# A change to a kernel

A Trainium2 kernel in raw Bass. Each change is traced through the code before it is run; then its result is given, and at the end why.

## The inputs

From the reference program:

~~~python
D_MODEL = 1024
BATCH = 1
SEQ = 512
DEPTH = 1
HEAD_DIM = 64
ROPE_DIM = HEAD_DIM // 4
ROPE_THETA = 500000.0
NORM_EPS = 1e-6
D_FF = 2816
NSA_HEADS = 8
NSA_KV_GROUPS = 2
NSA_HPG = NSA_HEADS // NSA_KV_GROUPS
CMP_BLOCK = 32
CMP_STRIDE = 16
CMP_HIDDEN = 2 * HEAD_DIM
SLC_BLOCK = 64
SLC_TOPN = 16
WIN = 512
Q_BLOCK = 128
FORCE = 1e9
DIL_PAIRS = ((128, 1), (512, 4), (2048, 16))
DIL_GROUPS = len(DIL_PAIRS)
DIL_HEADS = 4
DIL_BLOCK = 128
NSA_Q = NSA_HEADS * HEAD_DIM
NSA_KV = NSA_KV_GROUPS * HEAD_DIM
DIL_W = DIL_HEADS * HEAD_DIM
IN_SIZES = (NSA_Q, 6 * NSA_KV, 3 * NSA_HEADS, 3 * DIL_GROUPS * DIL_W, 2 * D_MODEL)
N_IN = sum(IN_SIZES)
NEG = -1e30
kernel_name = "hybrid_nsa_dilated_macaron_block"
_drawn_inputs = setup_inputs
def setup_inputs(seed: int = 0) -> dict:
    key = jax.random.key(seed)
    ks = jax.random.split(key, 20)
    f32 = jnp.float32
    def w(k, shape, fan_in):
        return jax.random.normal(k, shape, f32) * fan_in ** -0.5
    def gain(k, shape):
        return 1.0 + 0.02 * jax.random.normal(k, shape, f32)
    x = jax.random.normal(ks[0], (BATCH, SEQ, D_MODEL), f32)
    offset = jax.random.randint(ks[1], (BATCH, 1), 0, 4096, dtype=jnp.int32)
    positions = (offset + jnp.arange(SEQ, dtype=jnp.int32)[None, :]).astype(jnp.int32)
    return {
        "x": x,
        "positions": positions,
        "norm_ffn1": gain(ks[2], (DEPTH, D_MODEL)),
        "ffn1_w_in": w(ks[3], (DEPTH, D_MODEL, 2 * D_FF), D_MODEL),
        "ffn1_w_out": w(ks[4], (DEPTH, D_FF, D_MODEL), D_FF),
        "norm_mix": gain(ks[5], (DEPTH, D_MODEL)),
        "w_in": w(ks[6], (DEPTH, D_MODEL, N_IN), D_MODEL),
        "cmp_pos": 0.02 * jax.random.normal(ks[7], (DEPTH, 2, CMP_BLOCK, HEAD_DIM), f32),
        "cmp_w1": w(ks[8], (DEPTH, 2, CMP_BLOCK * HEAD_DIM, CMP_HIDDEN), CMP_BLOCK * HEAD_DIM),
        "cmp_w2": w(ks[9], (DEPTH, 2, CMP_HIDDEN, HEAD_DIM), CMP_HIDDEN),
        "w_branch_nsa": w(ks[10], (DEPTH, NSA_Q, D_MODEL), NSA_Q),
        "w_branch_dil": w(ks[11], (DEPTH, DIL_W, D_MODEL), DIL_W),
        "w_out": w(ks[12], (DEPTH, D_MODEL, D_MODEL), D_MODEL),
        "norm_ffn2": gain(ks[13], (DEPTH, D_MODEL)),
        "ffn2_w_in": w(ks[14], (DEPTH, D_MODEL, 2 * D_FF), D_MODEL),
        "ffn2_w_out": w(ks[15], (DEPTH, D_FF, D_MODEL), D_FF),
        "norm_final": gain(ks[16], (D_MODEL,)),
    }
def setup_inputs(seed=0):
    import zlib
    import numpy as np
    out = dict(_drawn_inputs(seed))
    spreads = {}
    factors = {'norm_ffn1': 6.455,
     'norm_mix': 8.0,
     'cmp_pos': 37.616,
     'norm_ffn2': 18.692,
     'norm_final': 8.163}
    for name, (base, spread) in spreads.items():
        noise = np.random.default_rng([zlib.crc32(name.encode()), seed]).standard_normal(out[name].shape)
        drawn = base * np.exp(spread * noise) if base else spread * noise
        out[name] = __import__('jax').numpy.asarray(drawn.astype(out[name].dtype))
    for name, factor in factors.items():
        out[name] = (out[name] * factor).astype(out[name].dtype)
    return out
~~~

## The kernel

This version passes the check below. Parts that the changes do not touch are left out, as marked.

~~~python
from contextlib import ExitStack
import numpy as np
import concourse.bass as bass
from concourse import mybir
ALU = mybir.AluOpType
ACT = mybir.ActivationFunctionType
AX = mybir.AxisListType
F32 = mybir.dt.float32
F32R = mybir.dt.float32r
BF16 = mybir.dt.bfloat16
I32 = mybir.dt.int32
P = 128
T = 512
D = 1024
FF = 2816
TT = T // P
KD = D // P
FT = FF // P
HALF = FT // 2
DH = 64
HPG = 4
NCMP = 31
NC = 32
KCOL = 512
GCOL = KCOL + 6 * P
DCOL = GCOL + 24
DW = 3 * 256
MCOL = DCOL + 3 * DW
SCALE = DH ** -0.5
EPS = 1e-6
BIG = 2.0 ** 100
THETA = 500000.0
TWO_PI = (6.28125, 0.0019350051879882812, 3.0199159819e-07)
MAGIC = 12582912.0
CLS = 4
BAND = T + CLS - 1
SLOT = 16 * P
NG = 24
VCOL = 2 * P + NG
# ... lines 40 to 55 left out
    for qt in range(TT):
# ... lines 57 to 61 left out
def build(nc, x, positions, norm_ffn1, ffn1_w_in, ffn1_w_out, norm_mix, w_in, cmp_pos, cmp_w1, cmp_w2,
# ... lines 63 to 65 left out
    with outer:
        def sem(name):
            return outer.enter_context(nc.semaphore(name))
        def sb(name, shape, dt=F32, scope=outer):
            return scope.enter_context(nc.sbuf_tensor(name, shape, dt))
# ... lines 71 to 91 left out
        ident = const[:, 0:P]
# ... lines 93 to 101 left out
        with ExitStack() as scope:
            pool = sb("pool", [P, 16, T], F32, scope)
            v_nsa = sb("v_nsa", [P, TT, 2, P], F32, scope)
            v_dil = sb("v_dil", [P, TT, 3, 256], F32, scope)
            k_cmp = sb("k_cmp", [P, P], F32, scope)
            v_cmp = sb("v_cmp", [NC, 2, DH], F32, scope)
            probs = sb("probs", [P, 2, 2 * T], F32, scope)
            probs_t = sb("probs_t", [P, 2, 2 * T], F32, scope)
            gates = sb("gates", [P, TT, 24], F32, scope)
            stat = sb("stat", [P, 2, 4, 4], F32, scope)
            mask = sb("mask", [P, 4 * P + BAND], BF16, scope)
            w2 = sb("w2", [P, 2, DH], F32, scope)
            hid = sb("hid", [DH, 2, P], F32, scope)
# ... lines 115 to 122 left out
        ident_b = mask[:, 0:P]
        causal_b = mask[:, P:2 * P]
        class_b = mask[:, 2 * P:3 * P]
        band_b = mask[:, 4 * P:4 * P + BAND]
        cmp_b = mask[:, 3 * P:4 * P]
        def of_class(t, r):
            return t.rearrange("p (i r) -> p r i", r=CLS)[:, r, :]
        ps = outer.enter_context(nc.psum_tensor("ps", [P, 8, T], F32))
        def ktiles(w):
            return w.rearrange("(k p) c -> p k c", p=P)
        win = ktiles(w_in[0])
        MU = []
        def columns(cols, c):
            MU.append((c * len(cols) * KD, [((i * KD * c, KD, c), win[:, :, at:at + c])
                                            for i, at in enumerate(cols)], True))
            return len(MU) - 1
        U_CTOK = columns([KCOL, KCOL + P], P)
        U_K = columns([KCOL + 2 * P, KCOL + 4 * P], P)
        MU.append((KD * VCOL, [((0, KD, VCOL), win[:, :, at:at + c], 0, to)
                               for at, c, to in ((KCOL + 3 * P, P, 0), (KCOL + 5 * P, P, P), (GCOL, NG, 2 * P))], True))
        U_V = len(MU) - 1
        U_Q = []
# ... lines 145 to 149 left out
        U_VD = [columns([DCOL + 2 * DW + g * 256, DCOL + 2 * DW + g * 256 + P], P) for g in range(3)]
        U_QK = [[columns([DCOL + g * 256 + hp * P, DCOL + DW + g * 256 + hp * P], P) for g in range(3)]
# ... lines 152 to 154 left out
        U_GM, U_BR = {}, {}
        def gate_unit(m):
            if m < KD:
                U_GM[m] = columns([MCOL + m * P, MCOL + D + m * P], P)
        gate_unit(0)
        gate_unit(1)
        for mm in range(KD // 2):
# ... lines 162 to 168 left out
        U_WO = []
        for mm in range(KD // 2):
# ... lines 171 to 173 left out
        FU = FT + 2 * KD
        MIX0 = FU
        FFN2 = MIX0 + len(MU)
        N_UNITS = FFN2 + FU
        landed_at = []
        total = [0, 0]
# ... lines 180 to 229 left out
        scores_psum = sem("scores_in_psum")
        bias_ready = sem("minus_max_ready")
        exp_ready = sem("exp_ready")
        factor_ready = sem("factor_ready")
        scaled_ready = sem("probs_scaled")
        trans_psum = sem("probs_t_in_psum")
        pt_act = sem("probs_t_copied_by_scalar")
        pt_dve = sem("probs_t_copied_by_vector")
        pv_psum = sem("pv_in_psum")
# ... lines 239 to 253 left out
        fin_dve = sem("final_by_vector")
        ITEMS = []
        for hh in range(HPG):
            for g in range(2):
                ITEMS.append(("cmp", hh, g))
                ITEMS += [("nsa", hh, g, qt) for qt in range(TT)]
        N_NSA = len(ITEMS)
        for hp in range(2):
            for hl in range(2):
                ITEMS += [("dil", hp, hl, r) for r in range(CLS)]
        def ends_pair(n):
            if n < N_NSA:
                return n // 10 if n % 10 == 9 else None
            return 4 + (n - N_NSA) // 8 if (n - N_NSA) % 8 == 7 else None
        Q_ROPE, Q_RAW, KS, KW = 0, 4, 8, 9
        QD = [10, 0]
        KDS = [13, 4]
        CH = [("t", U_CTOK, 0, "tok0"), ("t", U_CTOK, 1, "tok1"), ("t", U_K, 0, "ks"), ("t", U_K, 1, "kw")]
# ... lines 272 to 276 left out
        N_CH2 = len(CH)
        CH += [("t", U_QK[1][g], i, f"{'qk'[i]}d1{g}") for g in range(3) for i in range(2)]
        N_CH3 = len(CH)
# ... lines 280 to 285 left out
        ROPED = [c for c, ch in enumerate(CH) if ch[3] in roped_slot]
# ... lines 287 to 289 left out
        def final_view(tt):
            return w_raw[:, tt // 2, (tt % 2) * D:(tt % 2) * D + D]
        def tile_of(t, m):
            return t[:, bass.ds(m, 1), :].rearrange("p a t -> p (a t)")
        def before_in_slot(j):
            return j - 2
# ... lines 296 to 310 left out
        def width_of(j):
            if MIX0 <= j < FFN2:
                return MU[j - MIX0][0]
            return SLOT if j - (FFN2 if j >= FFN2 else 0) < FT else HALF * P
        def ends_unit(c):
            return last_chunk[CH[c][1]] == c
        def chunks(a, b):
            return [("chunk", c) for c in range(a, b)]
        N_PRE = N_CH1 + 1
        C_V, C_Q = 4, 8
        STEPS = [("first_chunks",), ("chunk", 2, (0, KD // 2)), ("rstd",), ("chunk", 2, (KD // 2, KD)),
# ... lines 322 to 325 left out
        def pieces_of(c):
            k = KD // 2 if CH[c][0] == "n" else KD // 4
            return [(c, at, at + k) for at in range(0, KD, k)]
        PIECES = [piece for c in range(N_PRE, len(CH)) for piece in pieces_of(c)]
        N_QKV = sum(c < N_CH3 for c, _, _ in PIECES)
        QKV_STEPS, LAST_STEP = N_NSA + 2, len(ITEMS) - 2
        FILL, done = {}, 0
        for n in range(-1, len(ITEMS)):
            if done == len(PIECES):
                break
            goal = (N_QKV * n / QKV_STEPS if n <= QKV_STEPS else
                    N_QKV + (len(PIECES) - N_QKV) * (n - QKV_STEPS) / (LAST_STEP - QKV_STEPS))
            two = n == -1 or done + 1.5 < goal or (n < N_NSA and n % 5 == 2)
            took = [piece for piece in PIECES[done:done + 1 + two] if piece[0] == PIECES[done][0]]
            FILL[n] = (took[0][0], (took[0][1], took[-1][2]))
            done += len(took)
        def filled(n):
            c, part = FILL.get(n, (0, (0, 0)))
            return c if part[1] == KD else None
        def fill_of(c):
            return [n for n, (cc, _) in FILL.items() if cc == c]
        assert done == len(PIECES) and max(fill_of(N_CH2 - 1)) < N_NSA - 2 and max(fill_of(N_CH3 - 1)) < N_NSA + 5 \
            and max(FILL) < len(ITEMS) - 1
        assert max(fill_of(N_CH2)) >= 18 and max(fill_of(N_CH3 - 2)) >= 28
        def by_class(name):
            return name in ("vd1", "vd2")
        def bank_of(c):
            return c % 4 if c < N_PRE else 7
        def wo_bank(m):
            return m % 2 + (4 if m >= 4 else 0)
        def splits_y(n):
            return n - N_NSA - 9 if 0 <= n - N_NSA - 9 < 5 else None
        def merge_banks(m):
            return ((7, 2), 0) if m % 2 == 0 else ((6, 3), 4)
        def gate_args(m):
            return (tmp_a[:, :], tmp_b[:, :]) if m % 2 == 0 else (square[:, 0, :], square[:, 1, :])
        block = outer.enter_context(nc.Block())
        def load(sp, j, s, pieces):
            for piece in pieces:
                (at, k, c), src = piece[0], piece[1]
                p0 = piece[2] if len(piece) > 2 else 0
                rows = src.shape[0]
                dst = w_raw[p0:p0 + rows, s, at:at + k * c].rearrange("p (k c) -> p k c", k=k)
                if len(piece) > 3:
                    dst = dst[:, :, piece[3]:piece[3] + src.shape[2]]
                sp.dma_start(dst, src).then_inc(landed[s], 16)
        def sync_ffn(sp, base, wi, wd, before=None):
            wi, wd = ktiles(wi[0]), ktiles(wd[0])
            k0 = base
            def up(i, s, wait):
                f = 2 * i + s
                if wait:
                    sp.wait_ge(lo_ready, k0 + f - 1)
                load(sp, None, (base + s) % 2,
                     [((0, KD, P), wi[:, :, bass.ds(f * P, P)]), ((KD * P, KD, P), wi[:, :, bass.ds(f * P + FF, P)])])
# ... lines 381 to 394 left out
        def _(sp):
            xv = x[0].rearrange("(t p) d -> p t d", p=P)
            def x_half(h):
                cols = slice(h * D // 2, (h + 1) * D // 2)
                for tt in range(TT):
                    sp.dma_start(x_nat[:, tt, cols], xv[:, tt, cols]).then_inc(x_landed[h], 16)
            sync_ffn(sp, 0, ffn1_w_in, ffn1_w_out, x_half)
            for u, (_, pieces, _) in enumerate(MU):
# ... lines 403 to 405 left out
                if u == U_Q[0]:
                    sp.wait_ge(proj_read, 2)
                    for kv in range(2):
                        for par in range(2):
                            for g in range(2):
                                sp.dma_start(pool[par * DH:par * DH + DH, 12 + 2 * kv + g, 0:T - par],
                                             pool[g * DH:g * DH + DH, 10 + kv, par:T]).then_inc(tokens_landed, 16)
            sync_ffn(sp, FFN2, ffn2_w_in, ffn2_w_out)
            ov = out[0].rearrange("(t p) d -> p t d", p=P)
# ... lines 415 to 419 left out
        def pool_squares(pe, n):
            for m in range(KD if n < 3 else KD - 1):
                v = KD * n + m
                pe.wait_ge(sq_ready, v + 1)
                if m == 0:
                    if n:
                        pe.wait_ge(col_psum, n)
                    nc.gpsimd.tensor_copy(sumsq[:, :], square[:, m % 2, :]).then_inc(acc_done, 1)
                else:
                    pe.wait_ge(acc_done, v)
                    nc.gpsimd.tensor_tensor(sumsq[:, :], sumsq[:, :], square[:, m % 2, :], ALU.add).then_inc(acc_done, 1)
# ... lines 431 to 462 left out
        def act_split(act, j, it=0):
            s, k = j % 2, j
            if j >= N_UNITS:
                return
            act.wait_ge(landed[s], landed_at[j] + 32 * it)
            if k >= 2:
                done, value = release(before_in_slot(j))
                act.wait_ge(done, value + 2 * it)
            w = width_of(j)
            nc.scalar.activation(w_hi[:, s, 0:w], w_raw[:, s, 0:w], ACT.Copy).then_inc(hi_ready, 1)
        def act_first_hi(act, m):
            act.wait_ge(xt_psum, m + 1)
            nc.scalar.activation(xg_hi[:, m, :], ps[:, m, :], ACT.Copy, scale=gains[:, 0, m:m + 1]).then_inc(g_hi, 1)
        def act_square(act, m):
            act.wait_ge(x_new, m + 1)
            if m >= 2:
                act.wait_ge(acc_done, m - 1)
            nc.scalar.activation(square[:, m % 2, :], xT[:, m, :], ACT.Square).then_inc(sq_ready, 1)
        def act_gain(act, n, m0, it=0):
            m, v = m0 + it, KD * n + m0 + it
            act.wait_ge(x_new, v + 1)
            if KD * n + m0 >= 2:
                act.wait_ge(acc_done, v - 1)
            if n < 3:
                nc.scalar.activation(tile_of(xg_hi, m), tile_of(xT, m), ACT.Copy,
                                     scale=gains[:, n, bass.ds(m, 1)]).then_inc(g_hi, 1)
            nc.scalar.activation(square[:, m0 % 2, :], tile_of(xT, m), ACT.Square).then_inc(sq_ready, 1)
            if n == 3:
                nc.scalar.activation(tile_of(xT, m), tile_of(xT, m), ACT.Copy,
                                     scale=gains[:, n, bass.ds(m, 1)]).then_inc(z_ready, 1)
        def act_std(act, n):
            act.wait_ge(var_ready, n + 1)
            w = TT + CLS if n == 1 else TT
            nc.scalar.activation(norm_s[:, 1, 0:w], norm_s[:, 0, 0:w], ACT.Sqrt).then_inc(std_ready, 1)
        def act_ffn(act, i, base, norm):
            S = ffn_sems[i]
            def evac(f):
                act.wait_ge(S["gate_scaled"], f + 1)
                nc.scalar.activation(tmp_a[:, :], tmp_a[:, :], ACT.Silu).then_inc(S["silu_ready"], 1)
                act.wait_ge(S["prod_ready"], f + 1)
                nc.scalar.activation(tile_of(p_hi, f), tmp_b[:, :], ACT.Copy).then_inc(S["prod_hi"], 1)
            act_std(act, norm)
            act_split(act, base + 2)
# ... lines 506 to 512 left out
            for s in range(2):
                act_split(act, base + FT + s)
                evac(FT - 2 + s)
                if i == 0 and s:
                    act.wait_ge(rope_args, 1)
                    nc.scalar.activation(sin_t[:, :], sin_t[:, :], ACT.Sin, scale=0.5).then_inc(rope_sines, 1)
                    nc.scalar.activation(cos_t[:, :], cos_t[:, :], ACT.Sin).then_inc(rope_sines, 1)
            with act.Fori(0, KD // 2 - 1) as it:
# ... lines 521 to 530 left out
        def act_exp(act, n):
            it, e, b = ITEMS[n], n % 2, 2 * (n % 2)
            act.wait_ge(bias_ready, n + 1)
            if n >= 2:
                act.wait_ge(trans_psum, n - 1)
            if it[0] == "cmp":
                nc.scalar.activation(probs[:, e, 0:P], probs[:, e, 0:P], ACT.Exp, scale=SCALE).then_inc(exp_ready, 1)
                return
            nk = (it[3] + 1) * P
            parts = [(0, nk, 0), (1, nk, 1)] if it[0] == "nsa" else [(0, T, 0), (1, 2 * P, 0)]
            for i, w, m in parts:
                last = nc.scalar.activation(probs[:, e, i * T:i * T + w], ps[:, b + i, 0:w], ACT.Exp,
                                            bias=stat[:, e, 1, m:m + 1], scale=SCALE,
                                            accum_out=stat[:, e, 2, i:i + 1])
            last.then_inc(exp_ready, 1)
        def act_copy_probs(act, n):
            it, e = ITEMS[n], n % 2
            act.wait_ge(trans_psum, n + 1)
            if n >= 2:
                act.wait_ge(pv_psum, n - 1)
            if it[0] == "cmp":
                nc.scalar.activation(probs_t[0:NC, e, 0:256], ps[0:NC, 4, 0:256], ACT.Copy).then_inc(pt_act, 1)
            else:
                nk = (it[3] + 1) * P if it[0] == "nsa" else T
                nc.scalar.activation(probs_t[:, e, 0:nk], ps[:, 4, 0:nk], ACT.Copy).then_inc(pt_act, 1)
        def act_y(act, n):
            act.wait_ge(pv_psum, n + 1)
            src, dst = ps[:, 6, :], y[:, ends_pair(n), :]
            if n >= N_NSA:
                src, dst = src.rearrange("p (r i) -> p r i", r=CLS), dst.rearrange("p (i r) -> p r i", r=CLS)
            nc.scalar.activation(dst, src, ACT.Copy).then_inc(y_read, 1)
        def act_sigmoid(act, m):
            if m >= 2:
                act.wait_ge(gm_scaled, m - 1)
            for i in range(2):
                last = nc.scalar.activation(gate_args(m)[i], gate_args(m)[i], ACT.Sigmoid)
            last.then_inc(sig_ready, 1)
        def act_split_y(act, c):
            act.wait_ge(y_read, c + 1)
            act.wait_ge(scores_psum, N_NSA + 8)
            nc.scalar.activation(y_parts[c][0][:, :], y[:, c, :], ACT.Copy).then_inc(y_hi_ready, 1)
        def act_attend(act, a, b):
            act_exp(act, a)
# ... lines 574 to 651 left out
        def link(dve, ins):
            chain[0] += 1
            ins.then_inc(dve_chain, 1)
            dve.wait_ge(dve_chain, chain[0])
        V = nc.vector
        def dve_split(dve, j, it=0, half=None):
            s, k = j % 2, j
            if j >= N_UNITS:
                return
            w = width_of(j)
            c = slice(0, w) if half is None else slice(half * w // 2, (half + 1) * w // 2)
            dve.wait_ge(hi_ready, k + 1 + 2 * it)
            lo = V.tensor_tensor(w_lo[:, s, c], w_raw[:, s, c], w_hi[:, s, c].bitcast(F32), ALU.subtract)
            if half != 0:
                lo.then_inc(lo_ready, 1)
        def dve_gain(dve, n, m0, it=0):
            m, v = m0 + it, KD * n + m0 + it
            if n < 3:
                dve.wait_ge(g_hi, v + 1)
                V.scalar_tensor_tensor(out=tile_of(xg_lo, m), in0=tile_of(xT, m), scalar=gains[:, n, bass.ds(m, 1)],
                                       in1=tile_of(xg_hi, m).bitcast(F32), op0=ALU.mult,
                                       op1=ALU.subtract).then_inc(g_lo, 1)
# ... lines 674 to 691 left out
        def dve_row(dve, n):
            dve.wait_ge(row_psum, n + 1)
            V.tensor_copy(rstd_row[:, :], ps[:, 6, :]).then_inc(row_ready, 1)
            dve.wait_ge(row_ready, n + 1)
        def dve_ffn(dve, i, base, norm):
            S = ffn_sems[i]
            def evac(f, s):
                dve.wait_ge(S["unit_done"], f + 1)
                V.tensor_tensor(tmp_a[:, :], ps[:, 2 * s, :], rstd_row[:, :], ALU.mult).then_inc(S["gate_scaled"], 1)
                if not (isinstance(f, int) and f == 0):
                    dve.wait_ge(S["prod_lo"], f)
                V.tensor_tensor(tmp_b[:, :], ps[:, 2 * s + 1, :], rstd_row[:, :], ALU.mult).then_inc(S["value_scaled"], 1)
                dve.wait_ge(S["silu_ready"], f + 1)
                dve.wait_ge(S["value_scaled"], f + 1)
                V.tensor_tensor(tmp_b[:, :], tmp_a[:, :], tmp_b[:, :], ALU.mult).then_inc(S["prod_ready"], 1)
                dve.wait_ge(S["prod_hi"], f + 1)
                V.tensor_tensor(tile_of(p_lo, f), tmp_b[:, :], tile_of(p_hi, f).bitcast(F32),
                                ALU.subtract).then_inc(S["prod_lo"], 1)
            def residual(m0, it=0):
                v = KD * (norm + 1) + m0 + it
                dve.wait_ge(S["unit_done"], FT + 2 * (m0 + it + 1))
                V.scalar_tensor_tensor(out=tile_of(xT, m0 + it), in0=ps[:, 4 + m0 % 2, :], scalar=0.5,
                                       in1=tile_of(xT, m0 + it), op0=ALU.mult, op1=ALU.add).then_inc(x_new, 1)
                dve_gain(dve, norm + 1, m0, it)
# ... lines 716 to 741 left out
        def dve_rope_tables(dve, part):
# ... lines 743 to 747 left out
            elif part == 1:
# ... lines 749 to 754 left out
                link(dve, V.scalar_tensor_tensor(out=turns, in0=angle, scalar=-1.0, in1=angle,
                                                 op0=ALU.mult, op1=ALU.max))
                V.tensor_scalar(cos_t[:, :], turns, -0.5, float(np.pi / 2), ALU.mult, ALU.add).then_inc(rope_args, 1)
                dve.wait_ge(rope_args, 1)
            else:
# ... lines 760 to 765 left out
        def dve_chunk(dve, c):
# ... lines 767 to 769 left out
            if kind == "n":
                dst = v_nsa[:, i, :, :].rearrange("p a c -> p (a c)") if name == "v" else v_dil[:, i, int(name[2]), :]
                at = TT + i if by_class(name) else i
                if name == "v":
                    V.tensor_scalar(gates[:, i, :], ps[:, b, 256:VCOL], rstd_col[:, i:i + 1], None, ALU.mult)
                V.tensor_scalar(dst, ps[:, b, 0:256], rstd_col[:, at:at + 1], None, ALU.mult).then_inc(proj_read, 1)
            elif name in ("gm0", "gm1", "gm2", "gm3"):
                if name == "gm0":
# ... lines 778 to 780 left out
            else:
                V.tensor_tensor(pool[:, slot_of[name], :], ps[:, b, :], rstd_row[:, :], ALU.mult).then_inc(proj_read, 1)
        def dve_tokens(dve):
            dve.wait_ge(tokens_landed, 16 * 8)
            dve.wait_ge(padded, 1)
            for kv in range(2):
                for g in range(2):
                    tv = pool[:, 12 + 2 * kv + g, :].rearrange("p (n j two) -> p j n two", n=NC, j=8)
                    av = probs_t[:, kv, 0:2 * 512].rearrange("p (j g n) -> p j g n", j=16, g=2)
                    for h in range(2):
                        last = V.tensor_tensor(
                            av[:, 8 * h:8 * h + 8, g, 0:NCMP], tv[:, :, h:h + NCMP, 0],
                            pos_t[:, kv, 8 * h:8 * h + 8].unsqueeze(2).broadcast_to([P, 8, NCMP]), ALU.add)
            last.then_inc(tok_ready, 1)
        def dve_prepare(dve, n):
            it, e, b = ITEMS[n], n % 2, 2 * (n % 2)
            dve.wait_ge(scores_psum, n + 1)
            if it[0] == "cmp":
                sc = ps[:, b, :].rearrange("p (q k) -> p q k", q=TT)[:, :, 0:NC]
                link(dve, V.tensor_reduce(stat[:, e, 0, 0:4], sc, AX.X, ALU.max))
                link(dve, V.tensor_scalar(stat[:, e, 0, 0:4], stat[:, e, 0, 0:4], -1e28, None, ALU.max))
                if n >= 2:
                    dve.wait_ge(trans_psum, n - 1)
                V.tensor_tensor(probs[:, e, 0:P].rearrange("p (q n) -> p q n", q=TT), sc,
                                stat[:, e, 0, 0:4].unsqueeze(2).broadcast_to([P, TT, NC]),
                                ALU.subtract).then_inc(bias_ready, 1)
                return
            nk = (it[3] + 1) * P
            if it[0] == "nsa":
                link(dve, V.tensor_reduce(stat[:, e, 0, 0:2], ps[:, b:b + 2, 0:nk], AX.X, ALU.max))
                V.tensor_scalar(stat[:, e, 1, 0:2], stat[:, e, 0, 0:2], -SCALE, None, ALU.mult).then_inc(bias_ready, 1)
            else:
                V.tensor_reduce(stat[:, e, 0, 0:1], ps[:, b, :], AX.X, ALU.max)
                link(dve, V.tensor_reduce(stat[:, e, 0, 1:2], ps[:, b + 1, 0:2 * P], AX.X, ALU.max))
                V.tensor_scalar(stat[:, e, 1, 0:1], stat[:, e, 0, 0:1], stat[:, e, 0, 1:2], -SCALE,
                                ALU.max, ALU.mult).then_inc(bias_ready, 1)
        def dve_factor(dve, n):
            it, e = ITEMS[n], n % 2
            dve.wait_ge(exp_ready, n + 1)
            if it[0] == "cmp":
                h = it[2] * HPG + it[1]
                link(dve, V.tensor_reduce(stat[:, e, 2, 0:4], probs[:, e, 0:P].rearrange("p (q n) -> p q n", q=TT),
                                          AX.X, ALU.add))
                link(dve, V.tensor_scalar(stat[:, e, 2, 0:4], stat[:, e, 2, 0:4], 0.5, None, ALU.max))
                link(dve, V.reciprocal(stat[:, e, 0, 0:4], stat[:, e, 2, 0:4]))
                V.tensor_tensor(stat[:, e, 3, 0:4], stat[:, e, 0, 0:4], gates[:, :, 3 * h], ALU.mult).then_inc(factor_ready, 1)
                dve.wait_ge(factor_ready, n + 1)
                v = probs[:, e, 0:P].rearrange("p (q n) -> p q n", q=TT)
                V.tensor_tensor(v, v, stat[:, e, 3, 0:4].unsqueeze(2).broadcast_to([P, TT, NC]),
                                ALU.mult).then_inc(scaled_ready, 1)
            elif it[0] == "nsa":
                h = it[2] * HPG + it[1]
                link(dve, V.reciprocal(stat[:, e, 0, 0:2], stat[:, e, 2, 0:2]))
                V.tensor_tensor(stat[:, e, 3, 0:2], stat[:, e, 0, 0:2], gates[:, it[3], 3 * h + 1:3 * h + 3],
                                ALU.mult).then_inc(factor_ready, 1)
                dve.wait_ge(factor_ready, n + 1)
                nk = (it[3] + 1) * P
                V.tensor_scalar(probs[:, e, 0:nk], probs[:, e, 0:nk], stat[:, e, 3, 0:1], None, ALU.mult)
                V.tensor_scalar(probs[:, e, T:T + nk], probs[:, e, T:T + nk], stat[:, e, 3, 1:2], None,
                                ALU.mult).then_inc(scaled_ready, 1)
            else:
                link(dve, V.tensor_tensor(stat[:, e, 2, 3:4], stat[:, e, 2, 0:1], stat[:, e, 2, 1:2], ALU.add))
                V.reciprocal(stat[:, e, 3, 0:1], stat[:, e, 2, 3:4]).then_inc(factor_ready, 1)
                dve.wait_ge(factor_ready, n + 1)
                v = probs[:, e, 0:T + 2 * P]
                V.tensor_scalar(v, v, stat[:, e, 3, 0:1], None, ALU.mult).then_inc(scaled_ready, 1)
        def dve_copy_probs(dve, n):
            it, e = ITEMS[n], n % 2
            dve.wait_ge(trans_psum, n + 1)
            if n >= 2:
                dve.wait_ge(pv_psum, n - 1)
            if it[0] == "cmp":
                V.tensor_copy(probs_t[0:NC, e, 256:T], ps[0:NC, 5, 256:T]).then_inc(pt_dve, 1)
                return
            nk = (it[3] + 1) * P if it[0] == "nsa" else 2 * P
            V.tensor_copy(probs_t[:, e, T:T + nk], ps[:, 5, 0:nk]).then_inc(pt_dve, 1)
        def dve_split_y(dve, c):
            dve.wait_ge(y_hi_ready, c + 1)
            V.tensor_tensor(y_parts[c][1][:, :], y[:, c, :], y_parts[c][0][:, :].bitcast(F32),
                            ALU.subtract).then_inc(y_lo_ready, 1)
        def dve_attend(dve, a, b):
            dve_prepare(dve, a)
# ... lines 863 to 884 left out
        def _(dve):
# ... lines 886 to 889 left out
            for m in range(KD):
# ... lines 891 to 893 left out
                V.scalar_tensor_tensor(out=xg_lo[:, m, :], in0=ps[:, m, :], scalar=gains[:, 0, m:m + 1],
                                       in1=xg_hi[:, m, :].bitcast(F32), op0=ALU.mult, op1=ALU.subtract).then_inc(g_lo, 1)
                if m < 2:
                    V.tensor_copy(xT[:, m, :], ps[:, m, :]).then_inc(x_new, 1)
# ... lines 898 to 901 left out
            for step in STEPS:
# ... lines 903 to 921 left out
                elif step[0] == "cmp_kv":
                    dve.wait_ge(cmp_psum, 1)
                    V.tensor_copy(k_cmp[:, 0:NC], ps[:, 7, 384:384 + NC])
                    V.tensor_copy(v_cmp[:, :, :].rearrange("p a c -> p (a c)"), ps[0:NC, 7, 0:P]).then_inc(cmp_ready, 1)
                    dve_split(dve, MIX0 + CH[C_Q + 3][1] + 2)
                elif step[0] == "attend":
# ... lines 928 to 966 left out
        mm = nc.tensor.matmul
        def three_pass(out, pairs, before=None, first=True, final=True):
            for i, ((ah, al), (bh, bl)) in enumerate(pairs):
                if before:
                    before(i)
                mm(out, ah, bh, start=(first and i == 0), stop=False)
                mm(out, ah, bl, start=False, stop=False)
                last = mm(out, al, bh, start=False, stop=(final and i == len(pairs) - 1))
            return last
        def wtile(s, at, c=P):
            return w_hi[:, s, at:at + c], w_lo[:, s, at:at + c]
        def pe_col(pe, n):
            pe.wait_ge(acc_done, KD * (n + 1))
            for tt in range(TT):
                last = mm(ps[:, 7, 2 * tt:2 * tt + 2], sumsq[:, tt * P:tt * P + P], ones[:, 0:2], start=True, stop=True)
            if n == 1:
                for c in range(CLS):
                    last = mm(ps[:, 7, 2 * (TT + c):2 * (TT + c) + 2], of_class(sumsq[:, :], c), ones[:, 0:2],
                              start=True, stop=True)
            last.then_inc(col_psum, 1)
        def pe_row(pe, n):
            pe.wait_ge(diag_ready, n + 1)
            for tt in range(TT):
                last = mm(ps[:, 6, tt * P:tt * P + P], ones, tmp_a[:, tt * P:tt * P + P], start=True, stop=True)
            last.then_inc(row_psum, 1)
        def part_of(hi_lo):
            return hi_lo[0][:, :], hi_lo[1][:, :]
        def pe_final(tt, m):
            return nc.tensor.transpose(ps[:, 2 * tt + m // 4, (m % 4) * P:(m % 4) * P + P],
                                       xT[:, m, tt * P:tt * P + P], ident)
        def pe_final_early(pe):
            pe.wait_ge(z_ready, KD - 1)
            for tt in range(TT):
                for m in range(KD - 1):
                    if m < 4 or tt < 2:
                        pe_final(tt, m)
        def moving(k):
            return xg_hi[:, k, :], xg_lo[:, k, :]
        def two_products(out, sl, before):
            for k in range(KD):
                before(k)
                for i in range(2):
                    last = three_pass(out[i], [(wtile(sl, (i * KD + k) * P), moving(k))], first=k == 0, final=k == KD - 1)
                    if k == KD - 1:
                        yield last
        def pe_ffn(pe, i, base, norm):
            S = ffn_sems[i]
            k0 = base
            def up(f, s, steps=()):
# ... lines 1016 to 1034 left out
                three_pass(ps[:, 2 * s + 1, :], v).then_inc(S["unit_done"], 1)
            def down(m0, it=0, first=False, between=None):
                bank = ps[:, 4 + m0 % 2, :]
                v = KD * (norm + 1) + m0 + it
# ... lines 1039 to 1077 left out
                def wm(t, k):
                    if name == "v":
                        return t[:, sl, k * VCOL:(k + 1) * VCOL]
                    return t[:, sl, 0:SLOT].rearrange("p (i k r) -> p i k r", i=2, k=KD)[:, :, k, :]
                def tokens(t, k):
                    return of_class(t[:, k, :], i) if by_class(name) else t[:, k, i * P:i * P + P]
                out_ = bank[:, 0:VCOL] if name == "v" else bank[:, 0:256].rearrange("p (i r) -> p i r", i=2)
                last = three_pass(out_, [((tokens(xg_hi, k), tokens(xg_lo, k)), (wm(w_hi, k), wm(w_lo, k)))
                                         for k in range(*part)], first=part[0] == 0, final=part[1] == KD)
            if part[1] == KD:
                last.then_inc(proj_psum, 1)
        def pe_scores(pe, n):
            it, b = ITEMS[n], 2 * (n % 2)
            if n >= 2:
                pe.wait_ge(exp_ready, n - 1)
            if it[0] == "cmp":
                _, hh, g = it
                rows = slice(g * DH, g * DH + DH)
                for qt in range(TT):
                    mm(ps[:, b, qt * P:qt * P + P], pool[rows, Q_RAW + hh, qt * P:qt * P + P], k_cmp[rows, :],
                       start=True, stop=False)
                    last = mm(ps[:, b, qt * P:qt * P + NC], ident_b, cmp_b[:, qt * NC:qt * NC + NC],
                              start=False, stop=True)
                last.then_inc(scores_psum, 1)
                return
            if it[0] == "nsa":
                _, hh, g, qt = it
                if g == 0 and qt == 0:
                    pe.wait_ge(rope_done, 3 + hh)
                rows, nk = slice(g * DH, g * DH + DH), (qt + 1) * P
                for i, keys in enumerate((KS, KW)):
                    mm(ps[:, b + i, 0:nk], pool[rows, Q_ROPE + hh, qt * P:qt * P + P], pool[rows, keys, 0:nk],
                       start=True, stop=False)
                    last = mm(ps[:, b + i, nk - P:nk], ident_b, causal_b, start=False, stop=True)
                last.then_inc(scores_psum, 1)
                return
            _, hp, hl, c = it
            rows = slice(hl * DH, hl * DH + DH)
            if n == N_NSA:
                pe.wait_ge(rope_done, ROPED.index(N_CH2))
            if n == N_NSA + 8:
                pe.wait_ge(rope_done, len(ROPED))
            q, k = ([pool[rows, s[hp] + g, :] for g in range(3)] for s in (QD, KDS))
            mm(ps[:, b, :], of_class(q[0], c), k[0], start=True, stop=False)
            mm(ps[:, b, :], ident_b, band_b[:, CLS - 1 - c:CLS - 1 - c + T], start=False, stop=True)
            for g, kept in ((1, causal_b), (2, class_b)):
                out_ = ps[:, b + 1, (g - 1) * P:g * P]
                mm(out_, of_class(q[g], c), of_class(k[g], c), start=True, stop=False)
                last = mm(out_, ident_b, kept, start=False, stop=True)
            last.then_inc(scores_psum, 1)
        def pe_transpose_probs(pe, n):
            it, e = ITEMS[n], n % 2
            pe.wait_ge(scaled_ready, n + 1)
            if n:
                pe.wait_ge(pt_act, n)
                pe.wait_ge(pt_dve, n)
            if it[0] == "cmp":
                for qt in range(TT):
                    last = nc.tensor.transpose(ps[0:NC, 4 + qt // 2, qt * P:qt * P + P],
                                               probs[:, e, qt * NC:qt * NC + NC], ident)
                last.then_inc(trans_psum, 1)
                return
            for i in range(2):
# ... lines 1141 to 1144 left out
        def pe_values(pe, n):
            it, e = ITEMS[n], n % 2
            pe.wait_ge(pt_act, n + 1)
            pe.wait_ge(pt_dve, n + 1)
            pair = n // 10 if n < N_NSA else 4 + (n - N_NSA) // 8
            if pair:
                pe.wait_ge(y_read, pair)
            if it[0] == "cmp":
                g = it[2]
                mm(ps[g * DH:g * DH + DH, 6, :], v_cmp[:, g, :], probs_t[0:NC, e, 0:T],
                   start=True, stop=False).then_inc(pv_psum, 1)
                return
            if it[0] == "nsa":
                _, hh, g, qt = it
                out_ = ps[g * DH:g * DH + DH, 6, qt * P:qt * P + P]
                for i in range(2):
                    for kt in range(qt + 1):
                        last = mm(out_, v_nsa[:, kt, i, g * DH:g * DH + DH],
                                  probs_t[:, e, i * T + kt * P:i * T + kt * P + P],
                                  start=False, stop=(i == 1 and kt == qt and qt == TT - 1))
                last.then_inc(pv_psum, 1)
                return
            _, hp, hl, c = it
# ... lines 1168 to 1170 left out
            for j, (g, kt, at) in enumerate(terms):
                last = mm(out_, v_dil[:, kt, g, cols], probs_t[:, e, at:at + P], start=(j == 0), stop=(j == len(terms) - 1))
            last.then_inc(pv_psum, 1)
        def pe_fill(pe, n):
            c, part = FILL[n]
            pe.wait_ge(lo_ready, MIX0 + CH[c][1] + 1)
            pe_chunk(pe, c, part)
# ... lines 1178 to 1194 left out
        def pe_merge_gate(pe, m, i):
            sl = (MIX0 + U_GM[m]) % 2
            last = three_pass(ps[:, merge_banks(m)[0][i], :], [(wtile(sl, (i * KD + k) * P), moving(k)) for k in range(KD)])
            if i:
                last.then_inc(gm_psum, 1)
        @block.tensor
        def _(pe):
            pe.wait_ge(const_landed, 16)
            for h in range(2):
# ... lines 1204 to 1210 left out
                if h == 0:
                    pe.wait_ge(vec_landed, 16 * 5)
                    nc.tensor.transpose(ps[:, 7, 0:64], vec_rows[:, :], ident[0:64, 0:64]).then_inc(gains_psum, 1)
            pe_ffn(pe, 0, 0, 0)
            for step in STEPS:
# ... lines 1216 to 1321 left out
_INS = ["x", "positions", "norm_ffn1", "ffn1_w_in", "ffn1_w_out", "norm_mix", "w_in", "cmp_pos", "cmp_w1",
        "cmp_w2", "w_branch_nsa", "w_branch_dil", "w_out", "norm_ffn2", "ffn2_w_in", "ffn2_w_out", "norm_final"]
def kernel(**inputs):
# ... lines 1325 to 1328 left out
    def give(name, a):
        arrays[name] = a
        args.append(nc.dram_tensor(name, a.shape, mybir.dt.from_np(a.dtype), kind="ExternalInput").ap())
# ... lines 1332 to 1336 left out
    args.append(nc.dram_tensor("out_0", (1, T, D), F32, kind="ExternalOutput").ap())
# ... lines 1338 to 1341 left out
~~~

## The check

Each version is built for the chip and then run in the instruction-level simulator with its race detector on. The run must end, and the outputs must be finite and agree with the reference within bounds. A version can fail by a data race, a semaphore race, a deadlock, NaN or inf, wrong values, a read of memory that it has not written, or a refusal by the build. The simulator fills memory that was never written with NaN and refuses most reads of bytes that still belong to an earlier tile.

## Change 1, to the kernel above

~~~diff
--- before.py
+++ after.py
@@ -108,7 +108,7 @@
             probs = sb("probs", [P, 2, 2 * T], F32, scope)
             probs_t = sb("probs_t", [P, 2, 2 * T], F32, scope)
             gates = sb("gates", [P, TT, 24], F32, scope)
-            stat = sb("stat", [P, 2, 4, 4], F32, scope)
+            stat = sb("stat", [P, 2, 4, 8], F32, scope)
             mask = sb("mask", [P, 4 * P + BAND], BF16, scope)
             w2 = sb("w2", [P, 2, DH], F32, scope)
             hid = sb("hid", [DH, 2, P], F32, scope)
@@ -254,16 +254,16 @@
         fin_dve = sem("final_by_vector")
         ITEMS = []
         for hh in range(HPG):
-            for g in range(2):
-                ITEMS.append(("cmp", hh, g))
-                ITEMS += [("nsa", hh, g, qt) for qt in range(TT)]
+            ITEMS.append(("cmp", hh))
+            ITEMS += [("nsa", hh, i, qt) for qt in range(TT) for i in range(2)]
         N_NSA = len(ITEMS)
+        PER_HH = N_NSA // HPG
         for hp in range(2):
             for hl in range(2):
                 ITEMS += [("dil", hp, hl, r) for r in range(CLS)]
         def ends_pair(n):
             if n < N_NSA:
-                return n // 10 if n % 10 == 9 else None
+                return n // PER_HH if n % PER_HH == PER_HH - 1 else None
             return 4 + (n - N_NSA) // 8 if (n - N_NSA) % 8 == 7 else None
         Q_ROPE, Q_RAW, KS, KW = 0, 4, 8, 9
         QD = [10, 0]
@@ -335,7 +335,7 @@
                 break
             goal = (N_QKV * n / QKV_STEPS if n <= QKV_STEPS else
                     N_QKV + (len(PIECES) - N_QKV) * (n - QKV_STEPS) / (LAST_STEP - QKV_STEPS))
-            two = n == -1 or done + 1.5 < goal or (n < N_NSA and n % 5 == 2)
+            two = n == -1 or done + 1.5 < goal or (n < N_NSA and n % PER_HH == 2)
             took = [piece for piece in PIECES[done:done + 1 + two] if piece[0] == PIECES[done][0]]
             FILL[n] = (took[0][0], (took[0][1], took[-1][2]))
             done += len(took)
@@ -346,7 +346,7 @@
             return [n for n, (cc, _) in FILL.items() if cc == c]
         assert done == len(PIECES) and max(fill_of(N_CH2 - 1)) < N_NSA - 2 and max(fill_of(N_CH3 - 1)) < N_NSA + 5 \
             and max(FILL) < len(ITEMS) - 1
-        assert max(fill_of(N_CH2)) >= 18 and max(fill_of(N_CH3 - 2)) >= 28
+        assert all(max(fill_of(N_CH2 + 2 * hh)) >= PER_HH * (hh + 1) - 3 for hh in range(3))
         def by_class(name):
             return name in ("vd1", "vd2")
         def bank_of(c):
@@ -534,7 +534,7 @@
             if n >= 2:
                 act.wait_ge(trans_psum, n - 1)
             if it[0] == "cmp":
-                nc.scalar.activation(probs[:, e, 0:P], probs[:, e, 0:P], ACT.Exp, scale=SCALE).then_inc(exp_ready, 1)
+                nc.scalar.activation(probs[:, e, 0:2 * P], probs[:, e, 0:2 * P], ACT.Exp, scale=SCALE).then_inc(exp_ready, 1)
                 return
             nk = (it[3] + 1) * P
             parts = [(0, nk, 0), (1, nk, 1)] if it[0] == "nsa" else [(0, T, 0), (1, 2 * P, 0)]
@@ -549,7 +549,7 @@
             if n >= 2:
                 act.wait_ge(pv_psum, n - 1)
             if it[0] == "cmp":
-                nc.scalar.activation(probs_t[0:NC, e, 0:256], ps[0:NC, 4, 0:256], ACT.Copy).then_inc(pt_act, 1)
+                nc.scalar.activation(probs_t[0:NC, e, 0:T], ps[0:NC, 4, :], ACT.Copy).then_inc(pt_act, 1)
             else:
                 nk = (it[3] + 1) * P if it[0] == "nsa" else T
                 nc.scalar.activation(probs_t[:, e, 0:nk], ps[:, 4, 0:nk], ACT.Copy).then_inc(pt_act, 1)
@@ -796,14 +796,14 @@
             it, e, b = ITEMS[n], n % 2, 2 * (n % 2)
             dve.wait_ge(scores_psum, n + 1)
             if it[0] == "cmp":
-                sc = ps[:, b, :].rearrange("p (q k) -> p q k", q=TT)[:, :, 0:NC]
-                link(dve, V.tensor_reduce(stat[:, e, 0, 0:4], sc, AX.X, ALU.max))
-                link(dve, V.tensor_scalar(stat[:, e, 0, 0:4], stat[:, e, 0, 0:4], -1e28, None, ALU.max))
+                sc = ps[:, b:b + 2, :].rearrange("p g (q k) -> p g q k", q=TT)[:, :, :, 0:NC]
+                top = stat[:, e, 0, :].rearrange("p (g q) -> p g q", g=2)
+                link(dve, V.tensor_reduce(top, sc, AX.X, ALU.max))
+                link(dve, V.tensor_scalar(stat[:, e, 0, :], stat[:, e, 0, :], -1e28, None, ALU.max))
                 if n >= 2:
                     dve.wait_ge(trans_psum, n - 1)
-                V.tensor_tensor(probs[:, e, 0:P].rearrange("p (q n) -> p q n", q=TT), sc,
-                                stat[:, e, 0, 0:4].unsqueeze(2).broadcast_to([P, TT, NC]),
-                                ALU.subtract).then_inc(bias_ready, 1)
+                V.tensor_tensor(probs[:, e, 0:2 * P].rearrange("p (g q n) -> p g q n", g=2, q=TT), sc,
+                                top.unsqueeze(3).broadcast_to([P, 2, TT, NC]), ALU.subtract).then_inc(bias_ready, 1)
                 return
             nk = (it[3] + 1) * P
             if it[0] == "nsa":
@@ -814,27 +814,28 @@
                 link(dve, V.tensor_reduce(stat[:, e, 0, 1:2], ps[:, b + 1, 0:2 * P], AX.X, ALU.max))
                 V.tensor_scalar(stat[:, e, 1, 0:1], stat[:, e, 0, 0:1], stat[:, e, 0, 1:2], -SCALE,
                                 ALU.max, ALU.mult).then_inc(bias_ready, 1)
+        def head_gates(hh, branch):
+            return gates[:, :, :].rearrange("p q (g h b) -> p b h g q", g=2, b=3)[:, branch, hh, :, :]
         def dve_factor(dve, n):
             it, e = ITEMS[n], n % 2
             dve.wait_ge(exp_ready, n + 1)
             if it[0] == "cmp":
-                h = it[2] * HPG + it[1]
-                link(dve, V.tensor_reduce(stat[:, e, 2, 0:4], probs[:, e, 0:P].rearrange("p (q n) -> p q n", q=TT),
-                                          AX.X, ALU.add))
-                link(dve, V.tensor_scalar(stat[:, e, 2, 0:4], stat[:, e, 2, 0:4], 0.5, None, ALU.max))
-                link(dve, V.reciprocal(stat[:, e, 0, 0:4], stat[:, e, 2, 0:4]))
-                V.tensor_tensor(stat[:, e, 3, 0:4], stat[:, e, 0, 0:4], gates[:, :, 3 * h], ALU.mult).then_inc(factor_ready, 1)
+                v = probs[:, e, 0:2 * P].rearrange("p (g q n) -> p g q n", g=2, q=TT)
+                total, factor = (stat[:, e, j, :].rearrange("p (g q) -> p g q", g=2) for j in (2, 3))
+                link(dve, V.tensor_reduce(total, v, AX.X, ALU.add))
+                link(dve, V.tensor_scalar(stat[:, e, 2, :], stat[:, e, 2, :], 0.5, None, ALU.max))
+                link(dve, V.reciprocal(stat[:, e, 0, :], stat[:, e, 2, :]))
+                inv = stat[:, e, 0, :].rearrange("p (g q) -> p g q", g=2)
+                V.tensor_tensor(factor, inv, head_gates(it[1], 0), ALU.mult).then_inc(factor_ready, 1)
                 dve.wait_ge(factor_ready, n + 1)
-                v = probs[:, e, 0:P].rearrange("p (q n) -> p q n", q=TT)
-                V.tensor_tensor(v, v, stat[:, e, 3, 0:4].unsqueeze(2).broadcast_to([P, TT, NC]),
-                                ALU.mult).then_inc(scaled_ready, 1)
+                V.tensor_tensor(v, v, factor.unsqueeze(3).broadcast_to([P, 2, TT, NC]), ALU.mult).then_inc(scaled_ready, 1)
             elif it[0] == "nsa":
-                h = it[2] * HPG + it[1]
+                _, hh, i, qt = it
                 link(dve, V.reciprocal(stat[:, e, 0, 0:2], stat[:, e, 2, 0:2]))
-                V.tensor_tensor(stat[:, e, 3, 0:2], stat[:, e, 0, 0:2], gates[:, it[3], 3 * h + 1:3 * h + 3],
+                V.tensor_tensor(stat[:, e, 3, 0:2], stat[:, e, 0, 0:2], head_gates(hh, 1 + i)[:, :, qt],
                                 ALU.mult).then_inc(factor_ready, 1)
                 dve.wait_ge(factor_ready, n + 1)
-                nk = (it[3] + 1) * P
+                nk = (qt + 1) * P
                 V.tensor_scalar(probs[:, e, 0:nk], probs[:, e, 0:nk], stat[:, e, 3, 0:1], None, ALU.mult)
                 V.tensor_scalar(probs[:, e, T:T + nk], probs[:, e, T:T + nk], stat[:, e, 3, 1:2], None,
                                 ALU.mult).then_inc(scaled_ready, 1)
@@ -850,7 +851,7 @@
             if n >= 2:
                 dve.wait_ge(pv_psum, n - 1)
             if it[0] == "cmp":
-                V.tensor_copy(probs_t[0:NC, e, 256:T], ps[0:NC, 5, 256:T]).then_inc(pt_dve, 1)
+                V.tensor_copy(probs_t[0:NC, e, T:2 * T], ps[0:NC, 5, :]).then_inc(pt_dve, 1)
                 return
             nk = (it[3] + 1) * P if it[0] == "nsa" else 2 * P
             V.tensor_copy(probs_t[:, e, T:T + nk], ps[:, 5, 0:nk]).then_inc(pt_dve, 1)
@@ -1086,30 +1087,35 @@
                                          for k in range(*part)], first=part[0] == 0, final=part[1] == KD)
             if part[1] == KD:
                 last.then_inc(proj_psum, 1)
+        def add_masks(outs, kept):
+            for g in range(2):
+                last = mm(outs[g], ident_b, kept, start=False, stop=True)
+            return last
         def pe_scores(pe, n):
             it, b = ITEMS[n], 2 * (n % 2)
             if n >= 2:
                 pe.wait_ge(exp_ready, n - 1)
             if it[0] == "cmp":
-                _, hh, g = it
-                rows = slice(g * DH, g * DH + DH)
+                hh = it[1]
                 for qt in range(TT):
-                    mm(ps[:, b, qt * P:qt * P + P], pool[rows, Q_RAW + hh, qt * P:qt * P + P], k_cmp[rows, :],
-                       start=True, stop=False)
-                    last = mm(ps[:, b, qt * P:qt * P + NC], ident_b, cmp_b[:, qt * NC:qt * NC + NC],
-                              start=False, stop=True)
+                    for g in range(2):
+                        rows = slice(g * DH, g * DH + DH)
+                        mm(ps[:, b + g, qt * P:qt * P + P], pool[rows, Q_RAW + hh, qt * P:qt * P + P], k_cmp[rows, :],
+                           start=(qt == 0), stop=False)
+                last = add_masks([ps[:, b + g, :].rearrange("p (q k) -> p q k", q=TT)[:, :, 0:NC] for g in range(2)],
+                                 cmp_b.rearrange("p (q n) -> p q n", q=TT))
                 last.then_inc(scores_psum, 1)
                 return
             if it[0] == "nsa":
-                _, hh, g, qt = it
-                if g == 0 and qt == 0:
+                _, hh, i, qt = it
+                if i == 0 and qt == 0:
                     pe.wait_ge(rope_done, 3 + hh)
-                rows, nk = slice(g * DH, g * DH + DH), (qt + 1) * P
-                for i, keys in enumerate((KS, KW)):
-                    mm(ps[:, b + i, 0:nk], pool[rows, Q_ROPE + hh, qt * P:qt * P + P], pool[rows, keys, 0:nk],
+                nk, keys = (qt + 1) * P, (KS, KW)[i]
+                for g in range(2):
+                    rows = slice(g * DH, g * DH + DH)
+                    mm(ps[:, b + g, 0:nk], pool[rows, Q_ROPE + hh, qt * P:qt * P + P], pool[rows, keys, 0:nk],
                        start=True, stop=False)
-                    last = mm(ps[:, b + i, nk - P:nk], ident_b, causal_b, start=False, stop=True)
-                last.then_inc(scores_psum, 1)
+                add_masks([ps[:, b + g, nk - P:nk] for g in range(2)], causal_b).then_inc(scores_psum, 1)
                 return
             _, hp, hl, c = it
             rows = slice(hl * DH, hl * DH + DH)
@@ -1132,9 +1138,10 @@
                 pe.wait_ge(pt_act, n)
                 pe.wait_ge(pt_dve, n)
             if it[0] == "cmp":
-                for qt in range(TT):
-                    last = nc.tensor.transpose(ps[0:NC, 4 + qt // 2, qt * P:qt * P + P],
-                                               probs[:, e, qt * NC:qt * NC + NC], ident)
+                for g in range(2):
+                    for qt in range(TT):
+                        at = (g * TT + qt) * NC
+                        last = nc.tensor.transpose(ps[0:NC, 4 + g, qt * P:qt * P + P], probs[:, e, at:at + NC], ident)
                 last.then_inc(trans_psum, 1)
                 return
             for i in range(2):
@@ -1146,21 +1153,21 @@
             it, e = ITEMS[n], n % 2
             pe.wait_ge(pt_act, n + 1)
             pe.wait_ge(pt_dve, n + 1)
-            pair = n // 10 if n < N_NSA else 4 + (n - N_NSA) // 8
+            pair = n // PER_HH if n < N_NSA else 4 + (n - N_NSA) // 8
             if pair:
                 pe.wait_ge(y_read, pair)
             if it[0] == "cmp":
-                g = it[2]
-                mm(ps[g * DH:g * DH + DH, 6, :], v_cmp[:, g, :], probs_t[0:NC, e, 0:T],
-                   start=True, stop=False).then_inc(pv_psum, 1)
+                for g in range(2):
+                    last = mm(ps[g * DH:g * DH + DH, 6, :], v_cmp[:, g, :], probs_t[0:NC, e, g * T:g * T + T],
+                              start=True, stop=False)
+                last.then_inc(pv_psum, 1)
                 return
             if it[0] == "nsa":
-                _, hh, g, qt = it
-                out_ = ps[g * DH:g * DH + DH, 6, qt * P:qt * P + P]
-                for i in range(2):
-                    for kt in range(qt + 1):
-                        last = mm(out_, v_nsa[:, kt, i, g * DH:g * DH + DH],
-                                  probs_t[:, e, i * T + kt * P:i * T + kt * P + P],
+                _, hh, i, qt = it
+                for kt in range(qt + 1):
+                    for g in range(2):
+                        last = mm(ps[g * DH:g * DH + DH, 6, qt * P:qt * P + P], v_nsa[:, kt, i, g * DH:g * DH + DH],
+                                  probs_t[:, e, g * T + kt * P:g * T + kt * P + P],
                                   start=False, stop=(i == 1 and kt == qt and qt == TT - 1))
                 last.then_inc(pv_psum, 1)
                 return
~~~

### Trace

1. Hunks in order.
 - `stat`: last axis 4 to 8.
 - `ITEMS`: one `("cmp", hh)`, then `("nsa", hh, i, qt)` with qt outer and i inner; new `PER_HH`; `ends_pair` follows it.
 - `FILL`: `two` uses `n % PER_HH == 2`; one assert is rewritten.
 - `act_exp`, `act_copy_probs`: cmp widths become 2P and T (bank 4).
 - `dve_prepare`, `dve_factor`, `head_gates`: cmp covers both groups (banks b, b+1); nsa gates are taken per group.
 - `dve_copy_probs`: cmp takes all of bank 5 to T:2T.
 - `add_masks`, `pe_scores`: group g goes to bank b+g, masks last, `start=(qt == 0)` for cmp.
 - `pe_transpose_probs`: cmp transposes go to bank 4+g.
 - `pe_values`: both groups per item, bank 6.

2. Item counts. Each hh gives 1 + 4*2 = 9 items, so `N_NSA` = 36, `PER_HH` = 9 and `len(ITEMS)` = 52. Pairs end at n = 8, 17, 26, 35; dil pairs end at 43 and 51. `pair = n // PER_HH` makes item 9 wait `y_read` 1, which `act_y(8)` posts after `pv_psum` 9. Every item still gives one increment each of `scores_psum`, `bias_ready`, `exp_ready`, `scaled_ready`, `trans_psum`, `pt_act`, `pt_dve` and `pv_psum`, so the n+1 and n-1 thresholds agree. The bodies of the attend loops are left out.

3. cmp scores with `start` only on qt = 0. Does qt = 1 accumulate onto stale data? The Trainium skill's PSUM page says a first matmul clears the written bits of the whole 2 KiB bank on the quadrants written, and a later matmul overwrites where the bit is clear. The output has 128 query partitions, so all four quadrants are cleared. qt = 0 sets columns 0:128; qt = 1 finds 128:256 clear and overwrites; qt = 3 does the same at 384:512. The mask then writes columns qt*128 + 0:32, all with bits set, and adds. `cmp_b` is [P,128] viewed as 4 by 32, which matches the [P,4,32] output, so mask column qt*NC+n meets score column qt*P+n as before.

4. Row tiles. Group 0 contracts partitions 0:64 into bank b; group 1 contracts 64:128 into bank b+1. Can different row tiles meet in one bank? No: each bank sees one 64-row tile, followed by a 128-row mask matmul that overlaps its rows. Matmuls start and complete in program order by the TensorE page, so the last mask's increment covers both banks. This holds for the nsa branch too.

5. Reuse of banks. `pe_scores(n)` waits `exp_ready` n-1, the exp of item n-2. For a cmp item that exp follows `bias_ready`, posted by the subtract, the last reader of b and b+1. One new access appears at n = 0: bank 1 is now written at the first cmp item, where only bank 0 was. Earlier chunks use banks `c % 4`. Is bank 1's last chunk read first? Scores need `k_cmp`, which DVE writes in the "cmp_kv" step; that step also splits the unit two past that of chunk `C_Q + 3` = 11, so chunk 9's DVE read appears to precede it. The starting waits of `pe_attend` are left out, so this stays a small residue.

6. `dve_prepare` for cmp. `sc` is [P,2,4,32], `top` is [P,2,4], and the reduce over X gives exactly that. The second op clamps all 8 columns, all just written. The subtract has one PSUM input and one SBUF input, three free dimensions; its destination of 256 elements fits `probs[:, e]` of 1024. Writing `probs` waits `trans_psum` n-1, the transposes of item n-2. Both linked ops keep read-after-write safe on VectorE.

7. `dve_factor` for cmp. Sums go to `stat[:, e, 2, :]`, clamped in place, reciprocal into row 0, product into row 3; each is linked or waited on by `factor_ready`. Does the reciprocal overwrite the maxima too early? The subtract's `bias_ready` precedes `exp_ready`, which this function waits for. The local name `total` shadows the outer list only inside this function, which does not use the outer one.

8. Gates. Column 3*(4g+hh)+branch was used before; `(g h b)` with g=2, b=3 gives h=4 and the same index. For hh=2, g=1, window: 12+6+2 = 20, and old 3*6+2 = 20. `head_gates(...)[:, :, qt]` is [P,2], matching `stat[:, e, 0, 0:2]`. cmp yields [P,2,4], matching `inv`.

9. nsa exp and scaling. `parts` stays `(0, nk, 0), (1, nk, 1)`, now meaning groups; maxima and sums per bank are per group, and factors 0 and 1 scale the halves at 0 and T. `it[3]` is still qt in every printed use. The rest of `pe_transpose_probs` is left out.

10. cmp transposes and copies. For g=1, qt=3, `at` is 224, ending at 256 = 2P. Bank 4 and bank 5 each receive 32 partitions by 512 columns, all written before the copies read them. ScalarE reads bank 4, VectorE bank 5, so no collision. The token scratch in `probs_t` was consumed before `cmp_ready`, through `cmp_psum`, so the wider write at item 0 does not overrun it.

11. Values. cmp g=0 starts on partitions 0:64 and g=1 on 64:128, separate quadrants, each full 512 columns. All following nsa matmuls use `start=False` on set bits and accumulate selected then window. Both write bank 6 from one row tile with different column tiles, which the skill permits. The last g=1 matmul posts `pv_psum`, and program order covers g=0. `v_nsa[:, kt, i, ...]` with i=0 pairs with KS and i=1 with KW, as before.

12. Filling. `QKV_STEPS` is 38, `LAST_STEP` 50. Chunk definitions are partly left out, so an exact `FILL` cannot be run. At `C_Q` = 8 with four q chunks and one further pre chunk, a plausible list is 11 value chunks at 2 pieces, then 6 and 6 at 4: 70 pieces, 1.84 per step. Chunk `N_CH2` would end near 27 (needed at least 6), +2 near 31 (at least 15), +4 near 36 (at least 24), the last near 38 (below 41), and the first group near 25 (below 34). The new assert is looser than the old 28, relative to the last use at item 26, but the estimate is far above both. A deadlock at `n == N_NSA` is closed by the kept assert `< N_NSA - 2`.

13. Space. `stat` grows from 128 to 256 bytes per partition, a small growth. Rows 0 to 3 keep their first columns, so dil and nsa indices remain valid.

14. Weighing. No printed line yields a fault. The riskiest new access is the first score write into bank 1 and the shared-start cmp group; the group closes by `start=(qt == 0)` clearing the whole bank, the bank by the `cmp_ready` dependency as far as shown. The remaining doubt is the unseen loop bodies and the fill asserts. The forecast is a pass.

Verdict before the run: it passes the check (chance of passing: 84 in 100).

### Result

The version passed the check. It also gave the right result on a Trainium2 chip.

## Why change 1 passed

A near version failed with a data race:

~~~text
PsumBankConflict: PSUM bank conflict (core 0): PE WRITE(ps) and the earlier PE WRITE(ps) both use PSUM bank 0, partitions 0-31, and nothing orders them: the earlier instruction is PE instruction #1996 and engine PE is only synchronized with PE instructions through #1987. PSUM collision: two Tensor Engine matmuls from different row tiles (stationary operands at SBUF partitions 0 and 64, tiling mode 64x128) write the same PSUM bank quadrant (partitions 0-127 and 0-127) without ordering. The PE array runs different row tiles of one tiling mode concurrently; on trn2 this is NRT error 1004 (PSUM_COLLISION) at 4 or more fp32 columns per matmul and silently wrong sums at 1-2 columns.
[cut]
~~~

From that version to this one:

~~~diff
--- before.py
+++ after.py
@@ -1089,8 +1089,6 @@
                 last.then_inc(proj_psum, 1)
         def add_masks(outs, kept):
-            for half in range(2):
-                for g in range(2):
-                    rows = slice((half + g) % 2 * DH, (half + g) % 2 * DH + DH)
-                    last = mm(outs[g], ident_b[rows], kept[rows], start=False, stop=(half == 1))
+            for g in range(2):
+                last = mm(outs[g], ident_b, kept, start=False, stop=True)
             return last
         def pe_scores(pe, n):
~~~

The place most easily broken is `pe_scores`, where the two groups' score matmuls now alternate. `rows = slice(g * DH, g * DH + DH)` puts their stationary operands at partitions 0 and 64, so they are different row tiles, which the PE array may run concurrently. They stay safe because g = 0 writes bank `b` and g = 1 writes bank `b + g`: no bank takes writes from both row tiles.

The masks keep that separation. In `add_masks`, `mm(outs[g], ident_b, kept, start=False, stop=True)` contracts all 128 partitions, so it is not one of the 64-row tiles.

The near version split each mask into halves with `rows = slice((half + g) % 2 * DH, ...)`. For `outs[0]`, half 0 uses rows 0 to 63 and half 1 uses rows 64 to 127, so one bank gets both row tiles with no ordering between them. The message reports this form: two PE writes to bank 0, stationary operands at partitions 0 and 64, mode 64x128. The pair is likely a half-1 mask in `outs[0]` and an earlier 64-row write there; the message does not name the lines. The rule comes from the message and the PSUM skill page, whose tiling quotation leaves ordering between row tiles to software.

The trace in hindsight. The forecast was right. Step 4 decided it: it keeps each bank to one 64-row tile and notes that the mask spans 128 rows. Its appeal to program order is not what protects one bank from two row tiles; the near run shows the order of issue is insufficient there.

On recount, 36 and 52 items, gate column 20 and `at` = 224 hold.

Steps 5 and 12 rested on left-out lines: step 5 inferred the first use of bank 1 from a partial `cmp_kv` order, and step 12 estimated 70 pieces from a plausible chunk list. The pass settles that the asserts hold and that the checker found no race or deadlock in this build; the chip run separately gave the right result.

To carry over. When a change interleaves or splits TensorE matmuls over partition halves, list for each PSUM bank and quadrant the stationary row tiles that write it: two different 64-row tiles of one tiling mode need separate banks or quadrants, or explicit ordering, because issue order is not enough.
